# A change to a kernel

A Trainium2 kernel in raw Bass. Each change is traced through the code before it is run; then its result is given, and at the end why.

## The inputs

From the reference program:

~~~python
D_MODEL = 2048
BATCH = 1
SEQ = 256
DEPTH = 2
N_MIXERS = 2
EPS = 1e-6
CHUNK = 128
GMLP_WIDTH = D_MODEL
GMLP_GROUP = 128
GMLP_GROUPS = GMLP_WIDTH // GMLP_GROUP
HEAD_DIM = 128
HEADS_PER_GROUP = D_MODEL // 256
DILATION_CONFIGS = ((128, 1), (512, 4), (2048, 16))
N_DIL = len(DILATION_CONFIGS)
ATTN_WIDTH = HEADS_PER_GROUP * HEAD_DIM
QKV_WIDTH = 3 * N_DIL * ATTN_WIDTH
ROT_DIM = HEAD_DIM // 4
ROPE_THETA = 500000.0
FFN_DIM = 5632
CONV_WIDTH = 3
kernel_name = "hybrid_gmlp_dilated_attn_convffn"
_drawn_inputs = setup_inputs
def setup_inputs(seed: int = 0) -> dict:
    key = jax.random.key(seed)
    ks = jax.random.split(key, 24)
    n_a = (DEPTH + 1) // 2
    n_b = DEPTH // 2
    f32 = jnp.float32
    def dense(k, shape, fan_in):
        return jax.random.normal(k, shape, f32) * (fan_in ** -0.5)
    def gain(k, shape):
        return 1.0 + 0.02 * jax.random.normal(k, shape, f32)
    return {
        "x": jax.random.normal(ks[0], (BATCH, SEQ, D_MODEL), f32),
        "a_ln": gain(ks[1], (n_a, D_MODEL)),
        "a_w_in": dense(ks[2], (n_a, D_MODEL, 2 * GMLP_WIDTH), D_MODEL),
        "a_sgu_ln_g": gain(ks[3], (n_a, GMLP_WIDTH)),
        "a_sgu_ln_b": 0.02 * jax.random.normal(ks[4], (n_a, GMLP_WIDTH), f32),
        "a_w_s": dense(ks[5], (n_a, GMLP_GROUPS, CHUNK, CHUNK), CHUNK),
        "a_b_s": gain(ks[6], (n_a, GMLP_GROUPS, CHUNK)),
        "a_w_out": dense(ks[7], (n_a, GMLP_WIDTH, D_MODEL), GMLP_WIDTH),
        "b_ln": gain(ks[8], (n_b, D_MODEL)),
        "b_w_qkv": dense(ks[9], (n_b, D_MODEL, QKV_WIDTH), D_MODEL),
        "b_w_o": dense(ks[10], (n_b, ATTN_WIDTH, D_MODEL), ATTN_WIDTH),
        "ffn_ln": gain(ks[11], (DEPTH, D_MODEL)),
        "ffn_w_gate": dense(ks[12], (DEPTH, D_MODEL, FFN_DIM), D_MODEL),
        "ffn_w_up": dense(ks[13], (DEPTH, D_MODEL, FFN_DIM), D_MODEL),
        "ffn_conv_w": dense(ks[14], (DEPTH, CONV_WIDTH, FFN_DIM), CONV_WIDTH),
        "ffn_conv_b": 0.02 * jax.random.normal(ks[15], (DEPTH, FFN_DIM), f32),
        "ffn_w_down": dense(ks[16], (DEPTH, FFN_DIM, D_MODEL), FFN_DIM),
        "final_ln": gain(ks[17], (D_MODEL,)),
    }
def setup_inputs(seed=0):
    import zlib
    import numpy as np
    out = dict(_drawn_inputs(seed))
    spreads = {}
    factors = {'a_ln': 3.035,
     'a_sgu_ln_g': 7.091,
     'a_sgu_ln_b': 6.998,
     'a_b_s': 4.583,
     'b_ln': 8.0,
     'ffn_ln': 3.277,
     'ffn_conv_b': 4.669,
     'final_ln': 2.82}
    for name, (base, spread) in spreads.items():
        noise = np.random.default_rng([zlib.crc32(name.encode()), seed]).standard_normal(out[name].shape)
        drawn = base * np.exp(spread * noise) if base else spread * noise
        out[name] = __import__('jax').numpy.asarray(drawn.astype(out[name].dtype))
    for name, factor in factors.items():
        out[name] = (out[name] * factor).astype(out[name].dtype)
    return out
~~~

## The kernel

This version passes the check below. Parts that the changes do not touch are left out, as marked.

~~~python
from contextlib import ExitStack
import numpy as np
import concourse.bass as bass
from concourse import mybir
F32 = mybir.dt.float32
F32R = mybir.dt.float32r
BF16 = mybir.dt.bfloat16
ACT = mybir.ActivationFunctionType
ALU = mybir.AluOpType
AX_X = mybir.AxisListType.X
P = 128
S = 256
D = 2048
KT = D // P
FFN = 5632
FB = FFN // P
HEADS = 8
GROUPS = 3
E = 128
CHUNK = 128
EPS = 1e-6
# ... lines 22 to 26 left out
UT = 8
RING = 4
AHEAD = 2
UC = UT * P
# ... lines 31 to 36 left out
HEAD_UNITS = 3 * GROUPS * KT // UT
U_WO = U_QKV + HEADS * HEAD_UNITS
U_F1 = U_WO + KT * HEADS // UT
U_D1 = U_F1 + 2 * FB * KT // UT
UNITS = U_D1 + KT * FB // UT
# ... lines 42 to 45 left out
P_D0 = P_F0 + FB
P_QKV = P_D0 + KT // 2
HEAD_PAIRS = 5
P_WO = P_QKV + HEADS * HEAD_PAIRS
# ... lines 50 to 63 stand in the diff
ADDED_F1 = 3 * (KT // 2)
GAINS = {0: C_ALN, 1: C_FLN, 2: C_BLN, 3: C_FLN + KT}
NORM_PAIRS = KT // 2
def pair_of(j):
# ... lines 68 to 70 left out
def gx_step(j):
    return 19 + 2 * j if j < NORM_PAIRS - 1 else 33
def wait_pos(eng, semaphore, value):
    if not isinstance(value, int) or value > 0:
# ... lines 75 to 81 stand in the diff
        def sem(name):
            return ctx.enter_context(nc.semaphore(name))
        row = 2 * S * 4
        sb("lead", [P, (-(-(-nc.sbuf_base // 64) * 64) % row) // 4])
        raw = [sb(f"raw{i}", [P, UC]) for i in range(RING)]
        w_hi = [sb(f"w_hi{i}", [P, UC], F32R) for i in range(RING)]
        w_lo = [sb(f"w_lo{i}", [P, UC], F32R) for i in range(RING)]
        h = sb("h", [P, KT, S])
        x_at = nc.sbuf_base + SKEW
        arena_at = x_at + KT * row
        arena_bytes = FB * row
        sb("moving", [P, (KT + FB) * 2 * S + 16])
        X = nc.alloc_sbuf_tensor_at("X", [P, KT, 2 * S], F32R, offset=x_at)
# ... lines 95 to 97 left out
        std = sb("std", [P, S])
        ssum = sb("ssum", [P, 2 * S])
        sq = sb("sq", [P, 2, S])
        mean_w = sb("mean_w", [P, P])
        eps = sb("eps", [P, 1])
        hc = sb("hc", [P, 2, S])
        tsum = sb("tsum", [P, 2, S])
        gu = sb("gu", [P, 2, S + 2])
        conv = sb("conv", [P, S])
# ... lines 107 to 112 stand in the diff
            assert at + int(np.prod(shape[1:])) * 4 <= arena_bytes
            return nc.alloc_sbuf_tensor_at(name, shape, dt, offset=arena_at + at)
        hid = place("hid", 0, [P, FB, 2 * S], F32R)
        BLK = S * 4
# ... lines 117 to 119 left out
        at = 4 * KT * BLK
# ... lines 121 to 130 left out
        at = HEADS * 2 * BLK
# ... lines 132 to 139 left out
        sm = place("sm", at, [P, SC])
        pt = place("pt", at + SC * 4, [P, SC])
        mask = place("mask", at + 2 * SC * 4, [P, SC])
        at += 3 * SC * 4
# ... lines 144 to 151 stand in the diff
        misc = ctx.enter_context(nc.psum_tensor("misc", [P, 512], F32))
        turn_ps = [sc_ps[:, 0, 0:S], sc_ps[:, 1, 0:S]]
        mix_ps = [sc_ps[:, 2, 0:S], misc[:, 0:S]]
# ... lines 155 to 165 stand in the diff
        ws_landed = sem("ws_landed")
        bs_landed = sem("bs_landed")
        mask_landed = sem("mask_landed")
        rope_landed = sem("rope_landed")
        out_written = sem("out_written")
        hi_ready = sem("hi_ready")
        lo_ready = sem("lo_ready")
        units_done = sem("units_done")
# ... lines 174 to 178 left out
        pair_summed = sem("pair_summed")
# ... lines 180 to 182 left out
        x_ready = sem("x_ready")
        x_squared = sem("x_squared")
        squared = sem("squared")
        ss_clear = sem("ss_clear")
        ss_added = sem("ss_added")
        ms_ready = sem("ms_ready")
        rms_ready = sem("rms_ready")
# ... lines 190 to 215 left out
        hid_ready = sem("hid_ready")
# ... lines 217 to 227 left out
        rsum_inv = sem("rsum_inv")
        normed = sem("normed")
        p_turned = sem("p_turned")
        pt_ready = sem("pt_ready")
# ... lines 232 to 242 stand in the diff
            return ap[:, None, :].broadcast_to([P, n, S])
        block = ctx.enter_context(nc.Block())
        @block.sync
        def _(sp):
            def load(u, q, slot):
                sp.dma_start(raw[slot][:, :], w_stream[u, :, :]).then_inc(raw_landed[slot], 16)
            sp.dma_start(vecs[:, :], vecs_d).then_inc(vecs_landed, 16)
            for slot in range(RING):
                load(slot, 0, slot)
            with sp.Fori(1, UNITS // RING) as q:
# ... lines 253 to 263 stand in the diff
            nc.gpsimd.memset(mean_w[:, :], 1.0 / D).then_inc(cleared, 1)
            nc.gpsimd.memset(eps[:, :], EPS).then_inc(cleared, 1)
            nc.gpsimd.memset(gu[:, :, 0:2], 0.0).then_inc(cleared, 1)
            nc.gpsimd.memset(vsum[:, :, :], 0.0).then_inc(cleared, 1)
            nc.gpsimd.memset(ident[:, :], 0.0).then_inc(cleared, 1)
# ... lines 269 to 271 left out
            def norm_sums(n, pairs):
                pool.wait_ge(ms_ready, n)
                nc.gpsimd.memset(ssum[:, :], 0.0).then_inc(ss_clear, 1)
                pool.wait_ge(ss_clear, n + 1)
                with pool.Fori(0, pairs) as i:
                    pool.wait_ge(squared, pairs * (n - 1) + 1 + i)
                    pool.wait_ge(ss_added, pairs * n + i)
                    nc.gpsimd.tensor_tensor(ssum[:, :], ssum[:, :], sq[:, :, :].rearrange("p a b -> p (a b)"),
                                            ALU.add).then_inc(ss_added, 1)
# ... lines 281 to 310 left out
            for j in range(KT // 2 - 1):
                pool.wait_ge(gelued, P_U + j + 1)
                pool.wait_ge(mix_ready, 2 * j + 2)
                nc.gpsimd.tensor_tensor(U[:, 2 * j:2 * j + 2, :], U[:, 2 * j:2 * j + 2, :],
                                        V[:, 2 * j:2 * j + 2, :], ALU.mult).then_inc(gated, 1)
            norm_sums(1, KT // 2)
            norm_sums(2, KT // 2)
            pool.wait_ge(units_done, U_QKV)
            pool.dma_start(rope[:, :, :], rope_d).then_inc(rope_landed, 16)
# ... lines 320 to 334 stand in the diff
                c = first + s + AHEAD
                slot, q = c % RING, rounds + c // RING
                act.wait_ge(raw_landed[slot], 16 * q + 16)
                wait_pos(act, units_done, RING * rounds + (c + 1 - RING))
                nc.scalar.activation(w_hi[slot][:, :], raw[slot][:, :], ACT.Copy).then_inc(hi_ready, 1)
            def settled():
                act.wait_ge(vecs_landed, 16)
            def high_copy(pair, s, done):
                act.wait_ge(units_done, done)
                nc.scalar.activation(hc[:, :, :], acc[s][:, :, 0:S], ACT.Copy).then_inc(hcopied, 1)
            def square_pair(n, pr):
                nc.scalar.activation(sq[:, :, :], h[:, pair_of(pr), :], ACT.Square).then_inc(squared, 1)
            def norm_pair(n, pr):
                wait_pos(act, ss_added, NORM_PAIRS * n + pr)
                settled()
                for b in range(2):
                    nc.scalar.activation(X[:, 2 * pr + b, 0:S], h[:, 2 * pr + b, :], ACT.Copy,
                                         scale=vecs[:, one(GAINS[n] + 2 * pr + b)]).then_inc(x_hi, 1)
                square_pair(n, pr)
            def rms(n):
                act.wait_ge(ms_ready, n + 1)
                act.wait_ge(cleared, 5)
                nc.scalar.activation(std[:, :], misc[:, 0:S], ACT.Sqrt, bias=eps[:, :]).then_inc(rms_ready, 1)
            def gelu_evac(pair, pr, stage, s, dst, done):
                if stage == 0:
                    high_copy(pair, s, done)
                if stage == 1:
                    act.wait_ge(pair_taken, pair + 1)
                    settled()
                    nc.scalar.activation(dst[:, pair_of(pr), :], gu[:, :, 2:S + 2], ACT.Gelu_apprx_tanh)\
# ... lines 365 to 385 stand in the diff
                taken = pair + 1 - (ADDED_F1 if layer else ADDED_F0)
                if stage == 0:
                    high_copy(pair, s, done)
                if stage == 1:
                    act.wait_ge(pair_taken, taken)
                    settled()
                    nc.scalar.activation(conv[:, :], gu[:, 0, 2:S + 2], ACT.Identity,
                                         bias=vecs[:, one(cv + 3 * FB + j)],
                                         scale=vecs[:, one(cv + 2 * FB + j)]).then_inc(tap2, 1)
                if stage == 2:
                    act.wait_ge(tap0, f + 1)
                    nc.scalar.activation(act_g[:, :], conv[:, :], ACT.Silu).then_inc(silued, 1)
                if stage == 3:
                    act.wait_ge(hid_made, f + 1)
                    settled()
                    nc.scalar.activation(hid[:, j, 0:S], hidden[:, :], ACT.Copy).then_inc(hid_hi, 1)
            def ffn(layer, u0, p0, ud, pd):
                if layer == 0:
                    rms(1)
                else:
                    for s in range(4, 12):
                        split_step(u0, s)
                        if s == 6:
                            rms(3)
                        for c, stage in DEEP_STAGES.get(s, ()):
# ... lines 411 to 440 stand in the diff
                at += n
            act.wait_ge(cleared, 5)
            nc.scalar.activation(std[:, 0:1], eps[:, :], ACT.Copy).then_inc(rms_ready, 1)
            act.wait_ge(vecs_landed, 16)
            b = 0
            for load, n in enumerate(X_LOADS):
                act.wait_ge(x_landed[load], 16)
                for _ in range(n):
                    nc.scalar.activation(X[:, b, 0:S], h[:, b, :], ACT.Copy, scale=vec(GAINS[0] + b)).then_inc(x_hi, 1)
# ... lines 450 to 452 left out
            for s in range(2, 6):
                for i in (2 * s - 4, 2 * s - 3):
                    wait_pos(act, ss_added, i - 1)
# ... lines 456 to 530 left out
            def softmax_exp(h_):
                for t, (a, b, _) in enumerate(score_parts):
                    act.wait_ge(maxed, 2 * h_ + t + 1)
                    nc.scalar.activation(sm[:, a:b], sm[:, a:b], ACT.Exp, bias=nmax[:, t:t + 1],
                                         accum_out=rsum[:, t:t + 1]).then_inc(exped, 1)
# ... lines 536 to 575 left out
            with act.Fori(0, 4) as i:
                for s in range(2, 6):
                    c = s // 2 - 1
                    split_step(U_WO, s, rounds=i)
                    if s % 2:
                        residual(3, P_WO + 2 * i + c, 2 * i + c)
# ... lines 582 to 594 stand in the diff
                c = first + s + AHEAD
                slot = c % RING
                dve.wait_ge(hi_ready, RING * rounds + c + 1)
                nc.vector.tensor_tensor(w_lo[slot][:, :], raw[slot][:, :], w_hi[slot][:, :], ALU.subtract)\
                    .then_inc(lo_ready, 1)
            def sum_pair(pair, s, added):
                dve.wait_ge(hcopied, pair + 1 - added)
                nc.vector.tensor_tensor(tsum[:, :, :], hc[:, :, :], acc[s][:, :, S:2 * S], ALU.add)\
                    .then_inc(pair_summed, 1)
            def inverse_rms(n):
                dve.wait_ge(rms_ready, n + 2)
                nc.vector.reciprocal(rinv[:, :], std[:, :]).then_inc(rinv_ready, 1)
                dve.wait_ge(rinv_ready, n + 1)
            def x_low(n, pr):
                for b in range(2):
                    dve.wait_ge(x_hi, KT * n + 2 * pr + b + 1)
                    nc.vector.scalar_tensor_tensor(X[:, 2 * pr + b, S:2 * S], h[:, 2 * pr + b, :],
                                                   vecs[:, one(GAINS[n] + 2 * pr + b)], X[:, 2 * pr + b, 0:S],
                                                   ALU.mult, ALU.subtract).then_inc(x_ready, 1)
# ... lines 614 to 620 left out
            def add_to_h(blocks_, source, done, summed, halves):
                dve.wait_ge(units_done, done)
                to = tsum[:, 0:source.shape[1], :]
                nc.vector.tensor_tensor(to, h[:, blocks_, :], source[:, :, 0:S], ALU.add).then_inc(half_added, 1)
                dve.wait_ge(half_added, halves + 1)
                nc.vector.tensor_tensor(h[:, blocks_, :], to, source[:, :, S:2 * S], ALU.add).then_inc(pair_summed, 1)
            def residual(n, pair, pr, s, done):
                add_to_h(pair_of(pr), acc[s][:, :, :], done, pair, NORM_PAIRS * (n - 1) + pr)
            def ffn_evac(layer, pair, j, stage, s):
                f = FB * layer + j
                cv = C_CONV + 4 * FB * layer
                if stage == 0:
                    scale_pair(pair, s, ADDED_F1 if layer else ADDED_F0)
                if stage == 1:
                    dve.wait_ge(tap2, f + 1)
                    nc.vector.scalar_tensor_tensor(conv[:, :], gu[:, 0, 1:S + 1], vecs[:, one(cv + FB + j)], conv[:, :],
                                                   ALU.mult, ALU.add).then_inc(tap1, 1)
                    dve.wait_ge(tap1, f + 1)
                    nc.vector.scalar_tensor_tensor(conv[:, :], gu[:, 0, 0:S], vecs[:, one(cv + j)], conv[:, :],
                                                   ALU.mult, ALU.add).then_inc(tap0, 1)
                if stage == 2:
                    dve.wait_ge(silued, f + 1)
                    dve.wait_ge(hid_ready, f + 1)
                    nc.vector.tensor_tensor(hidden[:, :], act_g[:, :], gu[:, 1, 2:S + 2], ALU.mult)\
                        .then_inc(hid_made, 1)
                if stage == 3:
                    dve.wait_ge(hid_hi, f + 1)
                    nc.vector.tensor_tensor(hid[:, j, S:2 * S], hidden[:, :], hid[:, j, 0:S], ALU.subtract)\
                        .then_inc(hid_ready, 1)
            def ffn(layer, u0, p0, ud, pd):
# ... lines 651 to 659 left out
                with dve.Fori(layer, FB // 2) as i:
                    for s in range(4, 12):
                        c = s // 4 - 1
                        split_step(u0, s, rounds=2 * i)
# ... lines 664 to 690 stand in the diff
            dve.wait_ge(vecs_landed, 16)
            pr = 0
            for load, n in enumerate(X_LOADS):
                for _ in range(n // 2):
# ... lines 695 to 845 left out
            with dve.Fori(0, 4) as i:
                for s in range(2, 6):
                    c = s // 2 - 1
                    if s % 2 == 0:
                        residual(3, P_WO + 2 * i + c, 2 * i + c, c, U_WO + 4 * i + 2 * (c + 1))
                    split_step(U_WO, s, rounds=i)
                    if s % 2:
                        x_low(3, 2 * i + c)
# ... lines 854 to 866 stand in the diff
                pe.wait_ge(lo_ready, u + 1)
                for n, (bank, moving, kt, first, last) in enumerate(tiles):
                    if needs:
                        needs(kt)
                    hi = w_hi[slot][:, n * P:(n + 1) * P]
                    lo = w_lo[slot][:, n * P:(n + 1) * P]
                    nc.tensor.matmul(bank, hi, moving[:, kt, :], start=first, stop=False)
                    op = nc.tensor.matmul(bank[:, S:2 * S], lo, moving[:, kt, 0:S], start=False, stop=last)
                op.then_inc(units_done, 1)
            def tiles_of(pair_set, moving, k_tiles, n):
# ... lines 877 to 882 stand in the diff
                    if n % per == 0:
                        wait_pos(pe, pair_summed, pair + n // per - 1)
                    multiply(u + n, n % RING, tiles_of(n // per, moving, k_tiles, n % per),
                             needs if n < k_tiles // UT else None)
                    if after:
                        after(n)
            def mean_square(n):
                pe.wait_ge(ss_added, NORM_PAIRS * (n + 1))
# ... lines 891 to 893 left out
                op.then_inc(ms_ready, 1)
            def normed_ready(n):
                return lambda kt: pe.wait_ge(x_ready, KT * n + kt + 1)
            def pairs_by_depth(u, pair, moving, needs, n=None, ms_at=5):
                for k in range(FIRST):
                    p, at = k % 2, k // 2 * FIRST_KT
                    if k < 2:
                        wait_pos(pe, pair_summed, pair + p - 1)
                    multiply(u + k, k % RING, [(acc[p][:, b, :], moving, kt, kt == 0, kt == KT - 1)
                                               for kt in range(at, at + FIRST_KT) for b in range(2)],
# ... lines 904 to 918 stand in the diff
                    for c in range(4):
                        wait_pos(pe, pair_summed, pd + 4 * i + c - 1)
                        for n in range(11):
                            def needs(kt, c=c, n=n):
                                if c == 0 and n < 6 and kt == FB - 1:
                                    pe.wait_ge(hid_ready, FB * (layer + 1) + 1)
                            multiply(ud + 44 * i + 11 * c + n, (11 * c + n) % RING, tiles_of(c % 2, hid, FB, n), needs)
# ... lines 926 to 1005 left out
            def head(h_, par, before, u, needs=None, first=False):
                for t in range(HEAD_UNITS):
# ... lines 1008 to 1011 left out
                    slot = (t + (0 if par == 0 else HEAD_UNITS)) % RING
# ... lines 1013 to 1035 left out
            def out_part(n, kts):
                for t, (bank, moving, kt, first, last_tile) in zip(kts, out_tiles(n, kts)):
                    hi, lo = w_hi[n][:, t * P:(t + 1) * P], w_lo[n][:, t * P:(t + 1) * P]
# ... lines 1039 to 1042 left out
            pe.wait_ge(lo_ready, U_WO + 1)
            pe.wait_ge(pair_summed, P_WO - 1)
            out_part(0, early)
            p_turn(last)
            pe.wait_ge(lo_ready, U_WO + 2)
            out_part(1, early)
            v_turn(last, 1)
            pe.wait_ge(lo_ready, U_WO + 3)
            pe.wait_ge(pair_summed, P_WO)
            out_part(2, early)
            attend(last, 1)
            pe.wait_ge(o_ready, HEADS)
            for n in range(3):
                out_part(n, [HEADS - 1]).then_inc(units_done, 1)
# ... lines 1057 to 1091 stand in the diff
def head_order():
    first, second, rest = list(range(HALF)), list(range(HALF, ROT)), list(range(ROT, E))
    return first + rest[:HALF] + second + rest[HALF:]
# ... lines 1095 to 1100 stand in the diff
    qkv = b_w_qkv.reshape(D, 3, GROUPS, HEADS, E).transpose(3, 2, 1, 0, 4)
# ... lines 1102 to 1108 stand in the diff
    return v.reshape(-1, P).T
def rope_table():
    inv = np.float32(THETA) ** (-np.arange(0, ROT, 2, dtype=np.float32) / np.float32(ROT))
    ang = (np.arange(S, dtype=np.float32)[:, None] * inv[None, :].astype(np.float32)).T
# ... lines 1113 to 1126 left out
def kernel(x, a_ln, a_w_in, a_sgu_ln_g, a_sgu_ln_b, a_w_s, a_b_s, a_w_out, b_ln, b_w_qkv, b_w_o,
# ... lines 1128 to 1130 left out
    f = np.asarray
    conv = [columns(v) for layer in range(2) for v in (*f(ffn_conv_w)[layer], f(ffn_conv_b)[layer])]
    arrays = {
        "w_stream": stream(f(a_w_in)[0], f(a_w_out)[0], f(b_w_qkv)[0], f(b_w_o)[0],
# ... lines 1135 to 1145 stand in the diff
    args = [nc.dram_tensor(name, a.shape, F32, kind="ExternalInput").ap() for name, a in arrays.items()]
    out = nc.dram_tensor("out", (S, D), F32, kind="ExternalOutput").ap()
    trunk(nc, *args, out)
    r = run_bass_kernel_spmd(nc, [arrays], core_ids=[0])
    return np.asarray(r.results[0]["out"]).reshape(1, S, D)
~~~

## The check

Each version is built for the chip and then run in the instruction-level simulator with its race detector on. The run must end, and the outputs must be finite and agree with the reference within bounds. A version can fail by a data race, a semaphore race, a deadlock, NaN or inf, wrong values, a read of memory that it has not written, or a refusal by the build. The simulator fills memory that was never written with NaN and refuses most reads of bytes that still belong to an earlier tile. The race detector takes semaphore waits and drains, with what follows from them, as order. Queue order serves between TensorE's matmuls and transposes, except in the row-tile case below; on another engine it does not order a compute instruction's write after an earlier compute instruction's read, whatever the distance. It also counts as data races, when nothing orders them, two engines on one PSUM bank and 32-partition quadrant, reads included; two matmuls from different row tiles of one tiling mode into one bank and quadrant; and two Pool instructions in which different Q7 cores both read or both write the same 16 partitions, the cores being counted from each operand's start partition. A wait on an engine's compute instruction covers its earlier compute instructions. Most reads of SBUF or PSUM bytes last written under another tensor's name are refused, padding included.

## Change 1, to the kernel above

~~~diff
--- before.py
+++ after.py
@@ -50,14 +50,17 @@
 P_F1 = P_WO + KT // 2
 P_D1 = P_F1 + FB
 X_LOADS = (2, 2, 4, 4, 4)
+COLS = 4 * P
+BLOCKS = D // COLS
 SKEW = 32
+LAST_UNITS = FB * 4 // UT
+ENDING = RING
 FIRST = 4 * KT // UT
 FIRST_KT = UT // 2
 DEEP_STAGES = {7: ((0, 0),), 8: ((0, 1),), 9: ((0, 2), (1, 0)), 10: ((0, 3), (1, 1)), 11: ((1, 2), (1, 3))}
 C_ALN, C_SG, C_SB, C_BLN = 0, KT, 2 * KT, 3 * KT
 C_FLN = 4 * KT
-C_FIN = 6 * KT
-C_CONV = 7 * KT
+C_CONV = 6 * KT
 VECS = C_CONV + 2 * 4 * FB
 ADDED_F0 = KT // 2
 ADDED_QKV = 2 * (KT // 2)
@@ -75,7 +78,7 @@
         eng.wait_ge(semaphore, value)
 Q0 = GROUPS * P
 SC = Q0 + GROUPS * S
-def trunk(nc, w_stream, x_t, vecs_d, ws_t, bs_row, mask_d, rope_d, out):
+def trunk(nc, w_stream, x_t, vecs_d, ws_t, bs_row, mask_d, rope_d, fin_row, out):
     with ExitStack() as ctx:
         def sb(name, shape, dt=F32):
             return ctx.enter_context(nc.sbuf_tensor(name, shape, dt))
@@ -107,6 +110,9 @@
         act_g = sb("act_g", [P, S])
         hidden = sb("hidden", [P, S])
         ident = sb("ident", [P, P])
+        y_rows = sb("y_rows", [P, 2, BLOCKS])
+        y_part = sb("y_part", [P, 2])
+        y_bias = sb("y_bias", [P, 2])
         fin_std = sb("fin_std", [P, 2])
         fin_rinv = sb("fin_rinv", [P, 2])
         def place(name, at, shape, dt=F32):
@@ -144,8 +150,9 @@
         nmax = place("nmax", at, [P, 2])
         rsum = place("rsum", at + 32, [P, 2])
         rrec = place("rrec", at + 64, [P, 2])
-        out_sb = [place(f"out_sb{t}", t * D * 4, [P, D]) for t in range(2)]
-        Y = nc.alloc_sbuf_tensor_at("Y", [P, KT, S], F32, offset=x_at)
+        Z = nc.alloc_sbuf_tensor_at("Z", [P, 2, D], F32, offset=x_at)
+        y_junk = nc.alloc_sbuf_tensor_at("y_junk", [P, 2, COLS], F32, offset=x_at + 2 * D * 4)
+        fin_gain = nc.alloc_sbuf_tensor_at("fin_gain", [P, D], F32, offset=x_at + 3 * D * 4)
         acc = [ctx.enter_context(nc.psum_tensor(f"acc{i}", [P, 2, 2 * S], F32)) for i in range(2)]
         sc_ps = ctx.enter_context(nc.psum_tensor("sc_ps", [P, 3, 512], F32))
         sc_flat = sc_ps[:, :, :].rearrange("p b c -> p (b c)")
@@ -155,11 +162,7 @@
         out_ps = sc_ps[:, 0, 0:S]
         Q1 = 512
         score_parts = ((0, Q0, 0), (Q0, SC, Q1))
-        turned = [[acc[0][:, 0, :], acc[0][:, 1, :]], [sc_ps[:, 0, :], sc_ps[:, 1, :]],
-                  [sc_ps[:, 2, :], misc[:, :]], [acc[1][:, 0, :], acc[1][:, 1, :]]]
-        fin_ms = acc[1][:, 1, 0:2]
-        def fin_turns(c, t):
-            return 2 * c + t + 1
+        turned = [sc_ps[:, 0, :], sc_ps[:, 1, :], sc_ps[:, 2, :], misc[:, :]]
         raw_landed = [sem(f"raw_landed{i}") for i in range(RING)]
         vecs_landed = sem("vecs_landed")
         x_landed = [sem(f"x_landed{i}") for i in range(len(X_LOADS))]
@@ -232,11 +235,23 @@
         attended = sem("attended")
         o_hi = sem("o_hi")
         o_ready = sem("o_ready")
-        y_ready = sem("y_ready")
-        y_turned = sem("y_turned")
-        y_done = [sem(f"y_done{t}") for t in range(2)]
-        fin_rms = sem("fin_rms")
-        fin_rinv_ready = sem("fin_rinv_ready")
+        h_to_turn = sem("h_to_turn")
+        h_turned = sem("h_turned")
+        fin_landed = sem("fin_landed")
+        first_half_done = sem("first_half_done")
+        y_added = sem("y_added")
+        y_squared = sem("y_squared")
+        y_gained = sem("y_gained")
+        y_parted = sem("y_parted")
+        y_biased = sem("y_biased")
+        fin_rms = [sem(f"fin_rms{t}") for t in range(2)]
+        fin_rinv_ready = [sem(f"fin_rinv_ready{t}") for t in range(2)]
+        y_out_dve = [sem(f"y_out_dve{t}") for t in range(2)]
+        y_out_act = [sem(f"y_out_act{t}") for t in range(2)]
+        def turned_h(t, c):
+            return h[:, 4 * c:4 * c + 4, P * t:P * (t + 1)]
+        def by_tile(ap):
+            return ap.rearrange("p (a b) -> p a b", a=4)
         def vec(c):
             return vecs[:, c:c + 1]
         def over(ap, n):
@@ -253,11 +268,18 @@
                 for slot in range(RING):
                     sp.wait_ge(lo_ready, RING * q + (slot + 1 - RING))
                     load(RING * q + slot, q, slot)
-            for c in range(4):
-                for t in range(2):
-                    sp.wait_ge(y_done[t], c + 1)
-                    sp.dma_start(out[P * t:P * (t + 1), 512 * c:512 * (c + 1)], out_sb[t][:, 512 * c:512 * (c + 1)])\
-                        .then_inc(out_written, 16)
+            def store(t, c):
+                sp.dma_start(out[P * t:P * (t + 1), COLS * c:COLS * (c + 1)], Z[:, t, COLS * c:COLS * (c + 1)])\
+                    .then_inc(out_written, 16)
+            for t in range(2):
+                sp.wait_ge(y_out_act[t], 1)
+                store(t, 1)
+                sp.wait_ge(y_out_dve[t], 1)
+                store(t, 3)
+                sp.wait_ge(y_out_act[t], 2)
+                store(t, 2)
+                sp.wait_ge(y_out_dve[t], 2)
+                store(t, 0)
             sp.wait_ge(out_written, 8 * 16)
         @block.gpsimd
         def _(pool):
@@ -320,15 +342,8 @@
             pool.dma_start(mask[:, :], mask_d).then_inc(mask_landed, 16)
             nc.gpsimd.memset(swap[:, :, :], 0.0).then_inc(swap_clear, 1)
             norm_sums(3, KT // 2)
-            pool.wait_ge(ms_ready, 4)
-            nc.gpsimd.memset(ssum[:, :], 0.0).then_inc(ss_clear, 1)
-            pool.wait_ge(ss_clear, 5)
-            for i in range(NORM_PAIRS):
-                n = 2 if i < NORM_PAIRS - 1 else 1
-                pool.wait_ge(squared, NORM_PAIRS * 3 + 1 + i)
-                pool.wait_ge(ss_added, NORM_PAIRS * 4 + i)
-                nc.gpsimd.tensor_tensor(ssum[:, 0:S * n], ssum[:, 0:S * n],
-                                        sq[:, 0:n, :].rearrange("p a b -> p (a b)"), ALU.add).then_inc(ss_added, 1)
+            pool.wait_ge(units_done, U_D1)
+            pool.dma_start(fin_gain[:, :], fin_row.partition_broadcast(P)).then_inc(fin_landed, 16)
         @block.scalar
         def _(act):
             def split_step(first, s, rounds=0):
@@ -365,21 +380,28 @@
                         .then_inc(gelued, 1)
             def residual(n, pair, pr):
                 act.wait_ge(pair_summed, pair + 1)
-                if n < 4:
-                    norm_pair(n, pr)
-                else:
-                    act.wait_ge(ss_added, NORM_PAIRS * n + pr)
-                    for b in range(2):
-                        nc.scalar.activation(Y[:, 2 * pr + b, :], h[:, 2 * pr + b, :], ACT.Copy,
-                                             scale=vec(C_FIN + 2 * pr + b)).then_inc(y_ready, 1)
-                    square_pair(n, pr)
-            def last_block(b):
-                act.wait_ge(pair_summed, P_D1 + KT // 2 + b)
-                if b == 0:
-                    act.wait_ge(ss_added, NORM_PAIRS * 5 - 1)
-                kt = KT - 2 + b
-                nc.scalar.activation(sq[:, b, :], h[:, kt, :], ACT.Square).then_inc(squared, 1)
-                nc.scalar.activation(Y[:, kt, :], h[:, kt, :], ACT.Copy, scale=vec(C_FIN + kt)).then_inc(y_ready, 1)
+                norm_pair(n, pr)
+            def h_turn(n):
+                act.wait_ge(h_to_turn, n + 1)
+                act.wait_ge(x_ready, 4 * KT)
+                act.wait_ge(squared, 4 * NORM_PAIRS)
+                nc.scalar.activation(h[:, 2 * n:2 * n + 2, :].rearrange("p a b -> p (a b)"), turned[n % 4], ACT.Copy)\
+                    .then_inc(h_turned, 1)
+            def y_square(c, t):
+                n = 2 * c + t
+                act.wait_ge(y_added, n + 1)
+                wait_pos(act, y_squared, n - 1)
+                nc.scalar.activation(by_tile(y_junk[:, t, :]), turned_h(t, c), ACT.Square,
+                                     accum_out=y_rows[:, t, c:c + 1]).then_inc(y_squared, 1)
+            def y_out(t):
+                act.wait_ge(y_biased, 1)
+                act.wait_ge(y_squared, 2 * BLOCKS - 1 + t)
+                nc.scalar.activation(fin_std[:, t:t + 1], y_rows[:, t, BLOCKS - 1:BLOCKS], ACT.Sqrt,
+                                     bias=y_bias[:, t:t + 1], scale=1.0 / D).then_inc(fin_rms[t], 1)
+                act.wait_ge(fin_rinv_ready[t], 1)
+                for c in (1, 2):
+                    at = Z[:, t, COLS * c:COLS * (c + 1)]
+                    nc.scalar.activation(at, at, ACT.Copy, scale=fin_rinv[:, t:t + 1]).then_inc(y_out_act[t], 1)
             def ffn_evac(layer, pair, j, stage, s, done):
                 f = FB * layer + j
                 cv = C_CONV + 4 * FB * layer
@@ -411,30 +433,37 @@
                             if stage == 0:
                                 wait_pos(act, pair_summed, p0 + c)
                             ffn_evac(1, p0 + c, c, stage, c, u0 + FIRST - 1 + c)
-                with act.Fori(layer, FB // 2) as i:
+                    for s in range(4, 12):
+                        c = s // 4 - 1
+                        split_step(u0 + FIRST, s)
+                        ffn_evac(1, p0 + 2 + c, 2 + c, s % 4, c, u0 + FIRST + 4 * (c + 1))
+                        for n in (0, 1) if s == 4 else (s - 3,):
+                            if n < NORM_PAIRS:
+                                h_turn(n)
+                with act.Fori(2 * layer, FB // 2) as i:
                     for s in range(4, 12):
                         c = s // 4 - 1
                         split_step(u0, s, rounds=2 * i)
                         ffn_evac(layer, p0 + 2 * i + c, 2 * i + c, s % 4, c, u0 + 8 * i + 4 * (c + 1))
                 def down(i, s):
                     c = s // 11 - 1
-                    if ud + 44 + s + AHEAD < UNITS or layer == 0 or i == 0:
-                        split_step(ud, s, rounds=11 * i)
+                    split_step(ud, s, rounds=11 * i)
                     if c >= 0 and s % 11 == 0:
-                        residual(2 + 2 * layer, pd + 4 * i + c, 4 * i + c)
+                        residual(2, pd + 4 * i + c, 4 * i + c)
                 if layer == 0:
                     with act.Fori(0, 2) as i:
                         for s in range(4, 48):
                             down(i, s)
-                else:
-                    for s in range(4, 48):
-                        down(0, s)
-                    nc.scalar.activation(std[:, 0:1], eps[:, :], ACT.Sqrt).then_inc(rms_ready, 1)
-                    for s in range(4, 44):
-                        down(1, s)
-                        if s == 39:
-                            last_block(0)
-                    last_block(1)
+            def last_down():
+                for s in range(4, BLOCKS * LAST_UNITS):
+                    if U_D1 + s + AHEAD < UNITS:
+                        split_step(U_D1, s)
+                    if s % LAST_UNITS < 2 and s >= LAST_UNITS:
+                        y_square(s // LAST_UNITS - 1, s % LAST_UNITS)
+                nc.scalar.activation(tsum[:, 0, 0:1], eps[:, :], ACT.Sqrt).then_inc(rms_ready, 1)
+                for t in range(2):
+                    y_square(BLOCKS - 1, t)
+                    y_out(t)
             at = 0
             for load, n in enumerate(X_LOADS):
                 act.dma_start(h[:, at:at + n, :], x_t[:, at:at + n, :]).then_inc(x_landed[load], 16)
@@ -582,13 +611,7 @@
             for s in range(2, 4):
                 split_step(U_F1, s)
             ffn(1, U_F1, P_F1, U_D1, P_D1)
-            act.wait_ge(ms_ready, 5)
-            nc.scalar.activation(fin_std[:, :], fin_ms, ACT.Sqrt, bias=eps[:, :]).then_inc(fin_rms, 1)
-            act.wait_ge(fin_rinv_ready, 1)
-            for c in range(4):
-                act.wait_ge(y_turned, fin_turns(c, 1))
-                nc.scalar.activation(out_sb[1][:, 512 * c:512 * (c + 1)], turned[c][1], ACT.Copy,
-                                     scale=fin_rinv[:, 1:2]).then_inc(y_done[1], 1)
+            last_down()
         @block.vector
         def _(dve):
             def split_step(first, s, rounds=0):
@@ -664,27 +687,56 @@
                         ffn_evac(layer, p0 + 2 * i + c, 2 * i + c, s % 4, c)
                 def down(i, s):
                     c = s // 11 - 1
-                    if ud + 44 + s + AHEAD < UNITS or layer == 0 or i == 0:
-                        split_step(ud, s, rounds=11 * i)
+                    split_step(ud, s, rounds=11 * i)
                     if c >= 0 and s % 11 == 0:
-                        residual(2 + 2 * layer, pd + 4 * i + c, 4 * i + c, c % 2, ud + 44 * i + 11 * (c + 1))
-                        if layer == 0:
-                            x_low(2, 4 * i + c)
+                        residual(2, pd + 4 * i + c, 4 * i + c, c % 2, ud + 44 * i + 11 * (c + 1))
+                        x_low(2, 4 * i + c)
                 if layer == 0:
                     with dve.Fori(0, 2) as i:
                         for s in range(4, 48):
                             down(i, s)
+            def y_add(c, t):
+                if c < BLOCKS - 1 or t:
+                    dve.wait_ge(units_done, U_D1 + LAST_UNITS * (c + 1))
                 else:
-                    for s in range(4, 48):
-                        down(0, s)
-                    for s in range(4, 44):
-                        down(1, s)
-                        if s == 39:
-                            last_block(0)
-                    last_block(1)
-            def last_block(b):
-                add_to_h(slice(KT - 2 + b, KT - 1 + b), acc[1][:, b:b + 1, :], UNITS - 5 if b == 0 else UNITS,
-                         P_D1 + KT // 2 - 1 + b, NORM_PAIRS * 4 - 1 + b)
+                    dve.wait_ge(first_half_done, 1)
+                dve.wait_ge(h_turned, NORM_PAIRS)
+                nc.vector.tensor_tensor(turned_h(t, c), by_tile(acc[c % 2][:, t, :]), turned_h(t, c), ALU.add)\
+                    .then_inc(y_added, 1)
+            def y_gain(c, t):
+                dve.wait_ge(fin_landed, 16)
+                dve.wait_ge(y_added, 2 * c + t + 1)
+                nc.vector.tensor_tensor(by_tile(Z[:, t, COLS * c:COLS * (c + 1)]), turned_h(t, c),
+                                        by_tile(fin_gain[:, COLS * c:COLS * (c + 1)]), ALU.mult).then_inc(y_gained, 1)
+            def y_out(t):
+                dve.wait_ge(fin_rms[t], 1)
+                nc.vector.reciprocal(fin_rinv[:, t:t + 1], fin_std[:, t:t + 1]).then_inc(fin_rinv_ready[t], 1)
+                dve.wait_ge(fin_rinv_ready[t], 1)
+                c = BLOCKS - 1
+                nc.vector.scalar_tensor_tensor(by_tile(Z[:, t, COLS * c:COLS * (c + 1)]), turned_h(t, c),
+                                               fin_rinv[:, t:t + 1], by_tile(fin_gain[:, COLS * c:COLS * (c + 1)]),
+                                               ALU.mult, ALU.mult).then_inc(y_out_dve[t], 1)
+                nc.vector.tensor_scalar(Z[:, t, 0:COLS], Z[:, t, 0:COLS], fin_rinv[:, t:t + 1], None, ALU.mult)\
+                    .then_inc(y_out_dve[t], 1)
+            def last_down():
+                for s in range(4, BLOCKS * LAST_UNITS):
+                    if U_D1 + s + AHEAD < UNITS:
+                        split_step(U_D1, s)
+                    if s >= LAST_UNITS:
+                        c, k = s // LAST_UNITS - 1, s % LAST_UNITS
+                        if k < 2:
+                            y_add(c, k)
+                        elif k < 4:
+                            y_gain(c, k - 2)
+                    if s == BLOCKS * LAST_UNITS - 3:
+                        dve.wait_ge(y_squared, 2 * (BLOCKS - 1))
+                        nc.vector.reduce_sum(y_part[:, :], y_rows[:, :, 0:BLOCKS - 1], AX_X).then_inc(y_parted, 1)
+                        dve.wait_ge(y_parted, 1)
+                        nc.vector.tensor_scalar(y_bias[:, :], y_part[:, :], 1.0 / D, EPS, ALU.mult, ALU.add)\
+                            .then_inc(y_biased, 1)
+                for t in range(2):
+                    y_add(BLOCKS - 1, t)
+                    y_out(t)
             nc.vector.memset(hidden[:, :], 0.0).then_inc(hid_ready, 1)
             nc.vector.memset(warm_r[:, :].bitcast(F32), 0.0).then_inc(warm_set, 1)
             nc.vector.memset(warm_b[:, :], 0.0).then_inc(warm_set, 1)
@@ -854,13 +906,7 @@
             for s in range(2, 4):
                 split_step(U_F1, s)
             ffn(1, U_F1, P_F1, U_D1, P_D1)
-            dve.wait_ge(fin_rms, 1)
-            nc.vector.reciprocal(fin_rinv[:, :], fin_std[:, :]).then_inc(fin_rinv_ready, 1)
-            dve.wait_ge(fin_rinv_ready, 1)
-            for c in range(4):
-                dve.wait_ge(y_turned, fin_turns(c, 0))
-                nc.vector.tensor_scalar(out_sb[0][:, 512 * c:512 * (c + 1)], turned[c][0], fin_rinv[:, 0:1], None,
-                                        ALU.mult).then_inc(y_done[0], 1)
+            last_down()
         @block.tensor
         def _(pe):
             def multiply(u, slot, tiles, needs=None):
@@ -877,6 +923,20 @@
                 at = [n * UT + t for t in range(UT)]
                 return [(acc[pair_set][:, a // k_tiles, :], moving, a % k_tiles, a % k_tiles == 0,
                          a % k_tiles == k_tiles - 1) for a in at]
+            def token_unit(u, slot, pair_set, moving, k0, k_tiles, needs=None):
+                pe.wait_ge(lo_ready, u + 1)
+                for j in range(2):
+                    kt = k0 + j
+                    if needs:
+                        needs(kt)
+                    hi, lo = w_hi[slot][:, COLS * j:COLS * (j + 1)], w_lo[slot][:, COLS * j:COLS * (j + 1)]
+                    for t in range(2):
+                        bank = acc[pair_set][:, t, :]
+                        xh, xl = moving[:, kt, P * t:P * (t + 1)], moving[:, kt, S + P * t:S + P * (t + 1)]
+                        nc.tensor.matmul(bank, xh, hi, start=(kt == 0), stop=False)
+                        nc.tensor.matmul(bank, xl, hi, start=False, stop=False)
+                        op = nc.tensor.matmul(bank, xh, lo, start=False, stop=(kt == k_tiles - 1))
+                op.then_inc(units_done, 1)
             def two_pairs(u, pair, moving, k_tiles, needs=None, after=None):
                 per = 2 * k_tiles // UT
                 for n in range(2 * per):
@@ -904,15 +964,54 @@
                              needs if p == 0 else None)
                     if n is not None and k == ms_at:
                         mean_square(n)
-            def product(u0, p0, pairs, moving, k_tiles, needs, n=None, ms_at=3, deep=False):
+            def product(u0, p0, pairs, moving, k_tiles, needs, n=None, ms_at=3, deep=False, turn=None):
                 if deep:
                     pairs_by_depth(u0, p0, moving, needs, n)
                 else:
                     two_pairs(u0, p0, moving, k_tiles, needs, (lambda k: mean_square(n) if k == ms_at else None)
                               if n is not None else None)
                 per = 4 * k_tiles // UT
-                with pe.Fori(1, pairs // 2) as i:
+                if turn:
+                    two_pairs(u0 + per, p0 + 2, moving, k_tiles, None, turn)
+                with pe.Fori(2 if turn else 1, pairs // 2) as i:
                     two_pairs(u0 + per * i, p0 + 2 * i, moving, k_tiles)
+            def h_turn(n):
+                wait_pos(pe, h_turned, n - 3)
+                for k in range(4):
+                    op = nc.tensor.transpose(turned[n % 4][:, P * k:P * (k + 1)],
+                                             h[:, 2 * n + k // 2, P * (k % 2):P * (k % 2 + 1)], ident[:, :])
+                op.then_inc(h_to_turn, 1)
+            def last_down():
+                pe.wait_ge(hid_ready, FB * 2)
+                for c in range(BLOCKS):
+                    if c < 2:
+                        pe.wait_ge(pair_summed, P_D1 - 1 + c)
+                    else:
+                        pe.wait_ge(y_added, 2 * (c - 1))
+                    u0 = U_D1 + LAST_UNITS * c
+                    for n in range(LAST_UNITS - (ENDING if c == BLOCKS - 1 else 0)):
+                        def needs(kt, c=c):
+                            if c == 0 and kt == FB - 1:
+                                pe.wait_ge(hid_ready, FB * 2 + 1)
+                        token_unit(u0 + n, (u0 + n) % RING, c % 2, hid, 2 * n, FB, needs)
+                c = BLOCKS - 1
+                for t in range(2):
+                    for n in range(LAST_UNITS - ENDING, LAST_UNITS):
+                        u = U_D1 + LAST_UNITS * c + n
+                        slot = u % RING
+                        pe.wait_ge(lo_ready, u + 1)
+                        for j in range(2):
+                            kt = 2 * n + j
+                            hi, lo = w_hi[slot][:, COLS * j:COLS * (j + 1)], w_lo[slot][:, COLS * j:COLS * (j + 1)]
+                            bank = acc[c % 2][:, t, :]
+                            xh, xl = hid[:, kt, P * t:P * (t + 1)], hid[:, kt, S + P * t:S + P * (t + 1)]
+                            nc.tensor.matmul(bank, xh, hi, start=False, stop=False)
+                            nc.tensor.matmul(bank, xl, hi, start=False, stop=False)
+                            op = nc.tensor.matmul(bank, xh, lo, start=False, stop=(kt == FB - 1))
+                        if t:
+                            op.then_inc(units_done, 1)
+                    if t == 0:
+                        op.then_inc(first_half_done, 1)
             def down(layer, ud, pd):
                 with pe.Fori(0, 2) as i:
                     pe.wait_ge(hid_ready, FB * (layer + 1))
@@ -1057,35 +1156,8 @@
             multiply(U_WO + 3, 3, out_tiles(3, range(HEADS)))
             with pe.Fori(1, KT // 4) as i:
                 two_pairs(U_WO + 4 * i, P_WO + 2 * i, OX, HEADS)
-            product(U_F1, P_F1, FB, X, KT, normed_ready(3), 3, deep=True)
-            down(1, U_D1, P_D1)
-            def turn(kt, t):
-                return nc.tensor.transpose(turned[kt // 4][t][:, P * (kt % 4):P * (kt % 4 + 1)],
-                                           Y[:, kt, P * t:P * (t + 1)], ident[:, :])
-            pe.wait_ge(y_ready, KT - 1)
-            def turn_four(c):
-                for t in range(2):
-                    for b in range(4):
-                        op = turn(4 * c + b, t)
-                    op.then_inc(y_turned, 1)
-            turn_four(0)
-            turn_four(1)
-            pe.wait_ge(ss_added, NORM_PAIRS * 5)
-            pe.wait_ge(squared, NORM_PAIRS * 4 + 1)
-            for t in range(2):
-                parts = [ssum[:, P * t:P * (t + 1)], ssum[:, S + P * t:S + P * (t + 1)], sq[:, 1, P * t:P * (t + 1)]]
-                for n, part in enumerate(parts):
-                    op = nc.tensor.matmul(fin_ms[:, t:t + 1], part, mean_w[:, 0:1], start=(n == 0), stop=(n == 2))
-            op.then_inc(ms_ready, 1)
-            turn_four(2)
-            pe.wait_ge(y_ready, KT)
-            for b in range(4):
-                op = turn(12 + b, 0)
-            op.then_inc(y_turned, 1)
-            pe.wait_ge(fin_rms, 1)
-            for b in range(4):
-                op = turn(12 + b, 1)
-            op.then_inc(y_turned, 1)
+            product(U_F1, P_F1, FB, X, KT, normed_ready(3), 3, deep=True, turn=h_turn)
+            last_down()
 def blocks(w):
     k, n = w.shape
     return w.reshape(k // P, P, n // P, P).transpose(2, 0, 1, 3)
@@ -1095,6 +1167,8 @@
 def by_depth(w):
     first = w[:4].reshape(2, 2, KT // FIRST_KT, FIRST_KT, P, P).transpose(2, 0, 3, 1, 4, 5)
     return np.concatenate([first.reshape(4, KT, P, P), w[4:]])
+def by_tokens(w):
+    return w.reshape(w.shape[0] // 4, 4, w.shape[1], P, P).transpose(0, 2, 1, 3, 4)
 def stream(a_w_in, a_w_out, b_w_qkv, b_w_o, gate, up, down):
     w_in = blocks(a_w_in)
     ffn = [np.stack([blocks(g), blocks(u)], 1) for g, u in zip(gate, up)]
@@ -1102,7 +1176,7 @@
     qk = qkv[:, :, 0:2][..., np.array(head_order())].reshape(HEADS, 2 * GROUPS, D, E)
     qkv = np.concatenate([qk, qkv[:, :, 2]], 1)
     parts = [by_depth(w_in[KT:]), w_in[:KT], by_depth(blocks(a_w_out)), ffn[0], blocks(down[0]),
-             qkv.reshape(-1, P, E), blocks(b_w_o), by_depth(ffn[1].reshape(-1, KT, P, P)), blocks(down[1])]
+             qkv.reshape(-1, P, E), blocks(b_w_o), by_depth(ffn[1].reshape(-1, KT, P, P)), by_tokens(blocks(down[1]))]
     tiles = np.concatenate([p.reshape(-1, P, P) for p in parts])
     return np.ascontiguousarray(tiles.reshape(UNITS, UT, P, P).transpose(0, 2, 1, 3)).reshape(UNITS, P, UC)
 def columns(v):
@@ -1135,11 +1209,12 @@
                            f(ffn_w_gate), f(ffn_w_up), f(ffn_w_down)),
         "x_t": f(x)[0].T.reshape(KT, P, S).transpose(1, 0, 2),
         "vecs_d": np.concatenate([columns(f(v)) for v in (a_ln[0], a_sgu_ln_g[0], a_sgu_ln_b[0], b_ln[0], ffn_ln[0],
-                                                          ffn_ln[1], final_ln)] + conv, 1),
+                                                          ffn_ln[1])] + conv, 1),
         "ws_t": f(a_w_s)[0].transpose(2, 0, 1),
         "bs_row": f(a_b_s)[0].reshape(1, -1),
         "mask_d": mask_table(),
         "rope_d": rope_table(),
+        "fin_row": f(final_ln).reshape(1, -1),
     }
     nc = bacc.Bacc("TRN2", target_bir_lowering=False, num_devices=1)
     arrays = {name: np.ascontiguousarray(a) for name, a in arrays.items()}
~~~

### Trace

1. The hunks, in order.
- Constants: COLS=512, BLOCKS=4, LAST_UNITS=44·4/8=22, ENDING=4. C_FIN goes, so C_CONV=6·KT.
- `trunk` gains `fin_row`. New SBUF `y_rows`, `y_part`, `y_bias`. Z, y_junk and fin_gain replace Y and out_sb over X.
- `turned` becomes four banks: sc_ps 0, 1, 2 and misc. New semaphores replace the old final ones.
- SP stores eight [128,512] pieces of Z.
- Pool: the fifth sum of squares goes; a gain DMA comes after `units_done` U_D1.
- ACT: the `n == 4` residual and `last_block` go; `h_turn`, `y_square`, `y_out`, `last_down` come. Round i=1 of F1 is unrolled.
- DVE: `y_add`, `y_gain`, `y_out`, `last_down`.
- PE: `token_unit`, `h_turn`, `last_down`, and `turn` in `product`.
- Host: `by_tokens` for the last down weights, final_ln moved from vecs to fin_row.

2. Weights. `blocks(down[1])` is [16,44,128,128]. `by_tokens` gives [4,44,4,128,128], so a unit of eight tiles is two k tiles by four column blocks. `w_hi[slot][:, COLS*j:COLS*(j+1)]` is k tile 2n+j over 512 output columns. Units: 4·22=88, equal to KT·FB/UT=88. The stationary operand `xh` is [k, 128 tokens], so the bank is tokens by 512 features, one whole bank. Start is at kt=0 only, once per bank t; the ending, n=18..21, uses `start=False` and stops at kt=43. hi·hi, lo·hi and hi·lo are all present. The layout agrees.

3. Overlay bytes. X holds 16·2048=32768 bytes at x_at. Z takes 0..16384, y_junk 16384..20480, fin_gain 24576..32768. They are disjoint and inside X. Is X still being read when fin_gain lands? `pool.wait_ge(units_done, U_D1)` follows the last F1 matmul, which is the last reader of X. Z and y_junk are written behind `y_added`, which follows unit U_D1+22. This closes. The other new tensors are tens of bytes, partly offset by 16 fewer vecs columns.

4. The transpose of h. After the deep first pairs, `two_pairs(u0 + per, p0 + 2, moving, k_tiles, None, turn)` runs eight units, n=0..7, and calls `h_turn(n)` after each. PE transposes blocks 2n and 2n+1 into `turned[n % 4]`: for n=0 sc_ps bank 0, for n=3 misc, for n=4 bank 0 again after `wait_pos(pe, h_turned, 1)`. Is h visible to PE? `normed_ready(3)` took x_ready up to 64, and those DVE instructions follow the residual writes of h. Is misc free at n=3? `rms(3)` reads it into std, and the pair sums PE has waited for come on DVE after `inverse_rms(3)`, which waits for `rms_ready`. Both questions close.

5. ACT side. The new unrolled loop, s=4..11, calls `split_step(u0 + FIRST, s)`, the same unit numbers as the former trip i=1 (rounds=2, so 8 more units). `ffn_evac` gets pair p0+2+c and done u0+8+4(c+1), also as before. At s=4 it calls `h_turn(0)` and `h_turn(1)`, then `h_turn(s-3)` up to n=7 at s=10. Each starts with
`act.wait_ge(h_to_turn, n + 1)`, `act.wait_ge(x_ready, 4 * KT)`, `act.wait_ge(squared, 4 * NORM_PAIRS)`.
x_ready: `normed_ready(3)` waits up to 16·3+16=64, so 64 is reachable. The third wait asks for `squared` >= 32. Does it ever reach 32?

6. Count of `squared`. The pool waits for norm n with `squared >= pairs*(n-1)+1+i`: norm 1 uses 1..8, norm 2 uses 9..16, norm 3 uses 17..24. Norm 0 appears not to be counted there, and a separate `x_squared` exists. The lines of norm 0 are partly left out, so the base needs a check from printed lines.

The old tail supplies it. Old `residual(4, ...)` ran at s=11, 22, 33, 44 of `down(0, s)` and s=11, 22, 33 of `down(1, s)`: seven squares. `last_block` added two, nine in all. Its final square writes `sq[:, 1, :]`, which PE read after `pe.wait_ge(squared, NORM_PAIRS * 4 + 1)`, that is 33. The other waits there do not cover the square of `last_block(1)`: `y_ready` KT-1=15 comes from 14 residual copies and one of `last_block(0)`, and the last add behind `ss_added` 40 waited for `squared` 32. Only the wait for 33 ordered that read, in a version that passes the race detector. For 33 to mean the ninth square, the count before the tail had to be 33-9=24 (a larger base would let PE through early; a smaller one would hang it). The old pool waits 25..32 for the first eight tail squares say the same.

7. Does the changed kernel add any increment? `square_pair` is now called only from `norm_pair`, through `residual` with n up to 3. `last_block` is gone, and `y_square` increments `y_squared` instead. The pool block that waited for 25..32 was removed, together with the nine squares that fed it. So `squared` stops at 24 while `h_turn(0)` waits for 32. The code left out is unchanged and already counted in the 24.

8. Consequence. ACT stops at s=4 of the unrolled round, inside `h_turn(0)`. `h_turned` stays 0. PE finishes `h_turn(3)` at most, since `h_turn(4)` waits for `h_turned` 1; ACT's weight splits have stopped too, so `hi_ready`, `lo_ready` and then `units_done` run dry. Nothing on another engine increments `squared`. The stop does not depend on the schedule.

9. Remaining places, briefly. The in-place copy over h reads the PSUM bank after `h_to_turn`, and the flat order (block, token half) matches `turned_h(t, c)`. `y_add(3, 0)` reads bank t=0 after `first_half_done`, while PE writes bank t=1, a different bank. The variance is rows 0..2 scaled plus EPS as bias, plus row 3 scaled by 1/D, which is right. fin_rinv is [P,1] per token partition, legal as a scalar. SP waits by per-tile counts: `y_out_act` 1 is c=1 and 2 is c=2; `y_out_dve` 1 is c=3 and 2 is c=0. They match. The exact shape returned by `partition_broadcast` on a [1,2048] row is not printed and remains a small build risk.

10. Ranking. The wait for `squared` >= 32 against a reachable 24 is certain and comes before all the new tail work. The accesses reached before it showed no race. The forecast is a hang, with ACT stuck in its first `h_turn`.

Verdict before the run: it deadlocks (chance of passing: 4 in 100).

### Result

The version deadlocked.

~~~text
DeadlockException: Deadlock detected!
simulate(): machine quiescent with 42 timeline(s) still parked — deadlock:
  core 0 I-11208: parked on SemWait { wait: SyncWait { sync_type: semaphore, id: 116, ant_name: Some("lo_ready"), wait_mode: sem_ge_reg, wait_value: None, wait_reg: Some("SP_tmp_94") }, receive_overhead_ns: 0 }
  core 0 I-2419: parked on SemWait { wait: SyncWait { sync_type: semaphore, id: 129, ant_name: Some("squared"), wait_mode: sem_ge_imm, wait_value: Some(32), wait_reg: None }, receive_overhead_ns: 8 }
  core 0 I-313: parked on SemWait { wait: SyncWait { sync_type: semaphore, id: 117, ant_name: Some("units_done"), wait_mode: sem_ge_imm, wait_value: Some(696), wait_reg: None }, receive_overhead_ns: 8 }
  core 0 I-4894: parked on SemWait { wait: SyncWait { sync_type: semaphore, id: 115, ant_name: Some("hi_ready"), wait_mode: sem_ge_reg, wait_value: None, wait_reg: Some("DVE_tmp_4891") }, receive_overhead_ns: 7 }
  core 0 I-9795: parked on SemWait { wait: SyncWait { sync_type: semaphore, id: 180, ant_name: Some("h_turned"), wait_mode: sem_ge_imm, wait_value: Some(1), wait_reg: None }, receive_overhead_ns: 29 }
[cut]
~~~

## Trying a fix

Steps 5 to 8 found it: the line parked on `squared` with wait value 32 is ACT in `h_turn(0)`, where the count stops at 24; `h_turned` 1 is PE before `h_turn(4)`. The repair waits for 24, the last square of norm 3, before the overwrite of `h`.

~~~diff
--- before.py
+++ after.py
@@ -385,5 +385,5 @@
                 act.wait_ge(h_to_turn, n + 1)
                 act.wait_ge(x_ready, 4 * KT)
-                act.wait_ge(squared, 4 * NORM_PAIRS)
+                act.wait_ge(squared, 3 * NORM_PAIRS)
                 nc.scalar.activation(h[:, 2 * n:2 * n + 2, :].rearrange("p a b -> p (a b)"), turned[n % 4], ACT.Copy)\
                     .then_inc(h_turned, 1)
~~~

`norm_sums(3, ...)` consumes `squared` 17 to 24, so 24 is reachable and still covers every square that reads `h`; `x_ready` 64 covers the copies and low parts. Later counts recounted from print agree: `h_turned` 8, `y_added` 2 and 4, `y_squared` 6, 7 and 8. The risk is a race or refusal in the tail, which the hang kept from running, such as the overlays on `X` or the accumulating squares. Chance of passing: 85 in 100.

The patched version passed the check.

The run confirms that 24 is reached and that the tail behind the hang passes; the patched version was not run on a chip. The patch cures the fault: ACT still waits for the last square of norm 3 before it overwrites `h`, and no overlap is given up. The forecast's "every square that reads `h`" is too wide: `y_square` also reads `h`, after the overwrite, behind `y_added`.

## Why change 1 failed

The rule that decides the case comes from the code: a wait for a value that the increments never reach never ends. Before the change the tail's nine squares carried `squared` to 33, so the waits above 24 could end. A chip would be harmed too: the Trainium skill's page on debugging hangs lists unsatisfiable semaphore waits as a cause of hangs (not run on a chip).

The trace in hindsight. The forecast was right, and by the real cause. Steps 6 and 7 decided it.
Step 7 is false in "together with the nine squares that fed it": the removed pool block waited for 25..32 and summed eight squares; the ninth was read by the tensor engine after the wait for 33.
Norm 0's lines are partly left out; step 6 inferred the base from printed waits. The patched version, which waits for 24, shows that at least 24 are reached, and the hang shows that 32 are not.
Step 8's stop before `h_turn(4)` is confirmed by the parked wait for `h_turned`. Step 9's doubt about `partition_broadcast` is settled: the build took it, and the patched version passed with it.

To carry over. When a change removes increments of a semaphore or adds a wait on it, recount the increments that can come before each wait; here a stage numbered 3 ends at 3·8 in `squared`, because norm 0 does not count there, but at 4·16 in `x_ready`.
